# A change to a kernel

A Trainium2 kernel in raw Bass. Each change is traced through the code before it is run; then its result is given, and at the end why.

## The inputs

From the reference program:

~~~python
D_MODEL = 1024
BATCH = 1
SEQ = 128
DEPTH = 2
DEC_BATCH = 1
DEC_SEQ = 256
PAST_LEN = 128
GRID_W = 64
HEAD_DIM = 64
NA_HEADS = 4
NA_WIDTH = NA_HEADS * HEAD_DIM
NA_WIN_ROWS = 8
NA_WIN_COLS = 16
NA_QBLK_COLS = 16
NA_KBLK_COLS = NA_QBLK_COLS + NA_WIN_COLS
SC_WIDTH = 256
DA_HEADS = 4
DA_DIM = 64
DA_QK_WIDTH = 2 * DA_HEADS * DA_DIM
DA_V_WIDTH = DA_HEADS * 2 * DA_DIM
MIX_WIDTH = NA_WIDTH + SC_WIDTH + DA_V_WIDTH
IN_WIDTH = 3 * NA_WIDTH + 3 * SC_WIDTH + 2 * DA_QK_WIDTH + DA_V_WIDTH
IN_SPLITS = (NA_WIDTH, 2 * NA_WIDTH, 3 * NA_WIDTH,
             3 * NA_WIDTH + SC_WIDTH, 3 * NA_WIDTH + 2 * SC_WIDTH, 3 * NA_WIDTH + 3 * SC_WIDTH,
             3 * NA_WIDTH + 3 * SC_WIDTH + DA_QK_WIDTH, 3 * NA_WIDTH + 3 * SC_WIDTH + 2 * DA_QK_WIDTH)
QBLK = 128
ROPE_BASE = 10000.0
N_EXPERTS = 16
N_EXPERT_GROUPS = 4
EXPERTS_PER_GROUP = N_EXPERTS // N_EXPERT_GROUPS
TOP_K = 2
D_EXPERT = 256
DEEPNORM_ALPHA = (2 * DEPTH) ** 0.25
LN_EPS = 1e-5
def setup_inputs(seed: int = 0) -> dict:
    key = jax.random.key(seed)
    def nrm(i, shape, std):
        return jax.random.normal(jax.random.fold_in(key, i), shape, jnp.float32) * std
    D = D_MODEL
    return {
        "x_prompt": nrm(0, (BATCH, SEQ, D), 1.0),
        "x_sample": nrm(1, (DEC_BATCH, DEC_SEQ, D), 1.0),
        "cache_na_k": nrm(2, (DEC_BATCH, DEPTH, PAST_LEN, NA_HEADS, HEAD_DIM), 1.0),
        "cache_na_v": nrm(3, (DEC_BATCH, DEPTH, PAST_LEN, NA_HEADS, HEAD_DIM), 1.0),
        "cache_da_k": nrm(4, (DEC_BATCH, DEPTH, PAST_LEN, 2 * DA_HEADS, DA_DIM), 1.0),
        "cache_da_v": nrm(5, (DEC_BATCH, DEPTH, PAST_LEN, DA_HEADS, 2 * DA_DIM), 1.0),
        "c": nrm(6, (DEC_BATCH, D), 1.0),
        "c_ctx": nrm(7, (D,), 1.0),
        "w_mod": nrm(8, (DEPTH, D, 6 * D), 0.5 * D ** -0.5),
        "b_mod": nrm(9, (DEPTH, 6 * D), 0.02),
        "w_in": nrm(10, (DEPTH, D, IN_WIDTH), D ** -0.5),
        "na_rel_bias": nrm(11, (DEPTH, NA_HEADS, 2 * NA_WIN_ROWS - 1, 2 * NA_WIN_COLS - 1), 0.1),
        "sc_conv_w": nrm(12, (DEPTH, 3, SC_WIDTH), 3 ** -0.5),
        "sc_conv_b": nrm(13, (DEPTH, SC_WIDTH), 0.02),
        "da_lambda": nrm(14, (DEPTH, 4, DA_DIM), 0.1),
        "da_norm_g": 1.0 + nrm(15, (DEPTH, 2 * DA_DIM), 0.02),
        "w_out": nrm(16, (DEPTH, MIX_WIDTH, D), DEEPNORM_BETA * MIX_WIDTH ** -0.5),
        "ln1_g": 1.0 + nrm(17, (DEPTH, D), 0.02),
        "ln1_b": nrm(18, (DEPTH, D), 0.02),
        "w_router": nrm(19, (D, N_EXPERTS), D ** -0.5),
        "b_router": nrm(20, (N_EXPERTS,), 0.01),
        "moe_w1": nrm(21, (DEPTH, N_EXPERTS, D, D_EXPERT), D ** -0.5),
        "moe_w3": nrm(22, (DEPTH, N_EXPERTS, D, D_EXPERT), D ** -0.5),
        "moe_w2": nrm(23, (DEPTH, N_EXPERTS, D_EXPERT, D), DEEPNORM_BETA * D_EXPERT ** -0.5),
        "ln2_g": 1.0 + nrm(24, (DEPTH, D), 0.02),
        "ln2_b": nrm(25, (DEPTH, D), 0.02),
    }
def setup_inputs(seed=0):
    import zlib
    import numpy as np
    out = dict(_drawn_inputs(seed))
    spreads = {}
    factors = {'cache_na_k': 7.546,
     'cache_na_v': 6.631,
     'na_rel_bias': 64.0,
     'sc_conv_b': 30.94,
     'da_lambda': 4.216,
     'da_norm_g': 28.77,
     'b_router': 2.704}
    for name, (base, spread) in spreads.items():
        noise = np.random.default_rng([zlib.crc32(name.encode()), seed]).standard_normal(out[name].shape)
        drawn = base * np.exp(spread * noise) if base else spread * noise
        out[name] = __import__('jax').numpy.asarray(drawn.astype(out[name].dtype))
    for name, factor in factors.items():
        out[name] = (out[name] * factor).astype(out[name].dtype)
    return out
~~~

## The kernel

This version passes the check below. Parts that the changes do not touch are left out, as marked.

~~~python
from contextlib import ExitStack
import numpy as np
import concourse.bass as bass
from concourse import mybir
ALU = mybir.AluOpType
ACT = mybir.ActivationFunctionType
AX = mybir.AxisListType
F32 = mybir.dt.float32
BF16 = mybir.dt.bfloat16
U32 = mybir.dt.uint32
P = 128
D = 1024
KC = D // P
DEPTH = 2
TILES = 3
T = TILES * P
# ... lines 17 to 21 left out
E = 16
GROUPS = 4
# ... lines 24 to 29 stand in the diff
MOST = (BLOCKS * DEPTH + 2) * 256
SCALE = DH ** -0.5
# ... lines 32 to 34 left out
LEAD = 1024
RING = 8
# ... lines 37 to 43 stand in the diff
QCH = {"daq": 0, "naq": 4, "scc": 6, "scx": 8, "scb": 10}
PIECES = [("dav", 0), ("dav", 1), ("nav", 0), ("dak", 0), ("dak", 1), ("daq", 0), ("daq", 1),
# ... lines 46 to 58 left out
SLOT_BANK = {"A": 0, "B": 2, "C": 4, "D": 6, "E": 7}
# ... lines 60 to 83 left out
def psum_plan():
    jobs, at = [], 0
# ... lines 86 to 110 left out
    turn, plan = {s: 0 for s in SLOT_BANK}, {}
# ... lines 112 to 116 left out
def hybrid_step_kernel(nc, walls, experts_in, x_in, cond_in, cache_in, bias_in, conv_in, lam_in, lamc_in, gain_in,
                       ln_in, router_in, brouter_in, bmod_in, bmod1_in, const_in,
                       y_prompt, y_sample, new_na_k, new_na_v, new_da_k, new_da_v):
    plan, turns = psum_plan()
    mod_d = nc.dram_tensor("mod_rows", [2, 4, D], F32, kind="Internal").ap()
    h2_d = nc.dram_tensor("h2_rows", [T, D], F32, kind="Internal").ap()
    moe_d = nc.dram_tensor("moe_rows", [BLOCKS * P, D], F32, kind="Internal").ap()
    with ExitStack() as ctx:
        def sb(name, shape, dt=F32):
            return ctx.enter_context(nc.sbuf_tensor(name, shape, dt))
        def sem(name):
            return ctx.enter_context(nc.semaphore(name))
# ... lines 129 to 136 left out
        shared = sb("shared", [P, 7680])
# ... lines 138 to 183 left out
        gidx = sb("gidx", [P, COLS], U32)
        gcol = [sb(f"gcol{b}", [P, 1], U32) for b in range(2)]
        is_half = sb("is_half", [P, COLS], U32)
        ridx = sb("ridx", [P, 2, TILES], U32)
        tab = sb("tab", [P, N_TAB])
        tabu = sb("tabu", [P, N_TAB], U32)
        from_block = sb("from_block", [P, 2], U32)
        gates = sb("gates", [P, 2, TILES])
        psum = ctx.enter_context(nc.psum_tensor("psum", [P, 8, 512], F32))
        ident = const[:, C_ID:C_ID + P]
# ... lines 194 to 197 left out
        h2 = shared[:, 0:3072].rearrange("p (t d) -> p t d", t=TILES)
        mix = tail[:, 0:TILES * D].rearrange("p (c t) -> p c t", c=8)
        hT = act_b.rearrange("p (k t) -> p k t", k=KC)
        kT = shared[:, 0:3072].rearrange("p (c t) -> p c t", c=6)
# ... lines 202 to 213 stand in the diff
        full = {s: sem(f"full_{s}") for s in SLOT_BANK}
        free = {s: sem(f"free_{s}") for s in SLOT_BANK}
# ... lines 216 to 243 left out
        kind_ready = sem("kind_ready")
        up_in = [sem(f"up_in{q}") for q in range(BUFS)]
# ... lines 246 to 253 stand in the diff
        silu_step = sem("silu_step")
        pick_in = [sem(f"pick_in{i}") for i in range(6)]
# ... lines 256 to 259 left out
        def claim(eng, L, name):
            slot, turn = plan[name]
            eng.wait_ge(free[slot], L * turns[slot] + turn + 1)
        def produced(ins, name):
            ins.then_inc(full[plan[name][0]], 1)
        def await_product(eng, L, name):
            slot, turn = plan[name]
            eng.wait_ge(full[slot], L * turns[slot] + turn + 1)
        def read_out(ins, name):
            ins.then_inc(free[plan[name][0]], 1)
        def await_read(eng, L, name):
            slot, turn = plan[name]
            eng.wait_ge(free[slot], L * turns[slot] + turn + 2)
# ... lines 273 to 280 left out
        def chain(eng, done):
            at = [0]
# ... lines 283 to 285 left out
            def link(ins):
                at[0] += 1
                ins.then_inc(done, 1)
                eng.wait_ge(done, at[0])
# ... lines 290 to 292 left out
        hid2, silu2 = (v.rearrange("p (j f) -> p j f", j=2) for v in (hid, silu))
        psA, psB, psC, psD = (psum[:, 0:2, :].rearrange("p a b -> p (a b)"), psum[:, 2, :],
                              psum[:, 4:6, :].rearrange("p a b -> p (a b)"), psum[:, 6, :])
        psD_a, psD_g = (psD.rearrange("p (j v f) -> p j v f", j=2, v=2)[:, :, v, :] for v in range(2))
        passed = {e: sem(f"passed_{e}") for e in ("sp", "pe", "act", "pool")}
        def stop_here(eng, name):
            eng.sem_inc(passed[name], 1)
        block = ctx.enter_context(nc.Block())
        @block.sync
        def _(sp):
# ... lines 303 to 313 left out
            with sp.Fori(0, DEPTH) as L:
# ... lines 315 to 320 left out
                def fill(L, turn):
                    for s in range(RING):
                        sp.wait_ge(ring_free, L * ITEMS + turn * RING + (s + 1))
                        sp.dma_start(ring[:, s, :], walls[(L * ITEMS + RING) + turn * RING + s]).then_inc(arrived[s], 16)
# ... lines 325 to 330 left out
                def load_up(e, q):
                    sp.dma_start(expert_w[:, q * EXPERT:q * EXPERT + UP], experts_in[e, :, 0:UP]).then_inc(up_in[q], 16)
                def load_down(e, q):
                    sp.dma_start(expert_w[:, q * EXPERT + UP:(q + 1) * EXPERT], experts_in[e, :, UP:EXPERT])\
                        .then_inc(down_in[q], 16)
# ... lines 336 to 344 left out
                with sp.If(second % 2 > 0):
                    sp.wait_ge(xg_in[1], second // 2 * 16)
                    stop_here(sp, "sp")
                with sp.Else():
                    sp.wait_ge(xg_in[0], second // 2 * 16)
# ... lines 350 to 354 left out
                active = sp.value_load(tabu[0:1, T_ACTIVE:T_ACTIVE + 1], min_val=1, max_val=E)
                for r in range(2, E):
                    q = r % BUFS
                    e = expert(L, r)
                    if r >= BUFS:
                        used = sp.value_load(tabu[0:1, T_CODE + r - BUFS + 1:T_CODE + r - BUFS + 2],
                                             min_val=256, max_val=MOST) // 256
                        sp.wait_ge(up_full, used)
                        stop_here(sp, "sp")
                    with sp.If(active > r):
                        load_up(e, q)
                        if r >= BUFS:
                            sp.wait_ge(down_full, used)
                            stop_here(sp, "sp")
                        load_down(e, q)
                    with sp.Else():
                        if r >= BUFS:
                            sp.wait_ge(down_full, used)
                        sp.sem_inc(up_in[q], 16)
                        sp.sem_inc(down_in[q], 16)
        @block.tensor
        def _(pe):
# ... lines 377 to 526 left out
            def router(L, t):
                await_read(pe, L, ("h2T", t))
                claim(pe, L, ("logit", t))
                for k in range(KC):
# ... lines 531 to 538 stand in the diff
                        ins = pe.transpose(psA[:, k * P:(k + 1) * P],
                                           xg[b].rearrange("p (a k) -> p a k", k=KC)[:, :, k], ident)
                    ins.then_inc(xT_full, 1)
                with pe.If(i % 2 > 0):
                    transposed(1)
                with pe.Else():
                    transposed(0)
            def lead_rows(columns):
                for k in columns:
                    for t in range(TILES):
                        ins = pe.matmul(psA[:, k * P:(k + 1) * P],
# ... lines 550 to 564 stand in the diff
                        ins = pe.matmul(psD[HALF * j:HALF * j + HALF, 0:DE], xT[:, k * P:k * P + HALF],
# ... lines 566 to 579 stand in the diff
                for n in range(2):
                    for k in range(2):
                        ins = pe.matmul(psC[:, 512 * n:512 * n + 512], hidT[:, k * P:(k + 1) * P],
                                        w[:, UP + D * k + 512 * n:UP + D * k + 512 * n + 512],
                                        start=(k == 0), stop=(k == 1))
                ins.then_inc(down_full, 1)
            def down_half_block(after, w):
                pe.wait_ge(hidT_ready, after)
                pe.wait_ge(yo_ready, after)
                for k in range(2):
                    for n in range(2):
                        ins = pe.matmul(psC[HALF * n:HALF * n + HALF, 0:512], hidT[:, HALF * k:HALF * k + HALF],
                                        w[:, UP + D * k + 512 * n:UP + D * k + 512 * n + 512],
                                        start=(k == 0), stop=(k == 1), skip_group_check=True)
                ins.then_inc(down_full, 1)
            def expert_buffer(q):
# ... lines 596 to 649 stand in the diff
                pe.sem_inc(s, 1)
            pe.sem_inc(xT_full, 2)
# ... lines 652 to 655 left out
            with pe.Fori(0, DEPTH) as L:
# ... lines 657 to 718 left out
                stop_here(pe, "pe")
                first = pe.value_load(from_block[0:1, 0:1], min_val=1, max_val=BLOCKS * DEPTH + 1)
# ... lines 721 to 727 stand in the diff
                    pe.wait_ge(mod1_ready, L + 2)
                    stop_here(pe, "pe")
# ... lines 730 to 735 left out
                produced(ins, "index")
# ... lines 737 to 750 stand in the diff
            restart, link = chain(act, act_done)
            copy = ACT.Copy
            def pre_normalise(layer, t):
                act.wait_ge(pre_rstd, 3 * layer + t + 1)
                act.activation(xn[:, t, :], x[:, t, :], ACT.Identity, scale=lnv[:, 3 + t, 1:2],
# ... lines 756 to 766 left out
            def project_out(L, n):
# ... lines 768 to 774 left out
                elif piece in KCH:
                    ins = act.activation(kT[:, KCH[piece] + 2 * piece_half + part, 0:T], bank(name)[:, 0:T], copy)
                else:
                    ins = act.activation(qT[:, QCH[piece] + 2 * piece_half + part, :], bank(name)[:, 0:T], copy,
                                         scale=SCALE if piece in ("daq", "naq") else 1.0)
                read_out(ins, name)
# ... lines 781 to 790 stand in the diff
            modulate_first(0)
            with act.Fori(0, DEPTH) as L:
                restart()
                for kind, *rank in projection_order():
# ... lines 795 to 802 left out
                    elif kind == "cacheT":
                        act.wait_ge(lam_dot, 2 * L + 2)
                        act.activation(lams[:, 2:4], lams[:, 0:2], ACT.Exp).then_inc(lam_exp, 1)
# ... lines 806 to 881 left out
                def h2T_out(t):
# ... lines 883 to 887 left out
                    act.dma_start(h2_d[t * P:(t + 1) * P, :], h2[:, t, :]).then_inc(h2_stored, 16)
# ... lines 889 to 899 left out
                stop_here(act, "act")
# ... lines 901 to 981 stand in the diff
                    act.activation(fetched[2 * t], fetched[2 * t], copy, scale=gates[:, 0, t:t + 1]).then_inc(first_gated, 1)
                with act.If(L < DEPTH - 1):
# ... lines 984 to 991 left out
        def _(dve):
            restart, link = chain(dve, dve_done)
            tt, ts, stt = dve.tensor_tensor, dve.tensor_scalar, dve.scalar_tensor_tensor
# ... lines 995 to 999 left out
            def variance(n):
                link(dve.bn_aggr(mv[:, n % 3, :], stats[:, n % 3, :, :].rearrange("p a b -> p (a b)")))
                ts(lnv[:, n % 3, 0:1], mv[:, n % 3, 1:2], EPS, None, ALU.add).then_inc(stats_ready, 1)
            def pre_stats(t, layer):
# ... lines 1004 to 1007 left out
                dve.sem_inc(pre_full, 1)
                dve.bn_aggr(mv[:, 3 + t, :], stats[:, 3 + t, :, :].rearrange("p a b -> p (a b)")).then_inc(pre_mv, 1)
            def mod_out(L, v):
# ... lines 1011 to 1014 left out
                if v == 4:
                    link(stt(mrow[:, v - 2, :], bank(name)[:, 0:256], 1.0, mrow[:, v - 2, :], ALU.add, ALU.add))
                else:
                    link(tt(mrow[:, v - 2, :], bank(name)[:, 0:256], mrow[:, v - 2, :], ALU.add))
# ... lines 1019 to 1028 stand in the diff
            dve.wait_ge(cond_in_s, 16)
            dve.wait_ge(cond_exp, 1)
            link(ts(conds[:, 1, :, :], conds[:, 0, :, :], 1.0, None, ALU.add))
            link(dve.reciprocal(conds[:, 0, :, :], conds[:, 1, :, :]))
# ... lines 1033 to 1039 left out
            def first_mods_out(layer, b):
# ... lines 1041 to 1048 left out
                ts(modT[:, :, 1, :], modT[:, :, 1, :], 1.0, None, ALU.add).then_inc(mod1_ready, 1)
# ... lines 1050 to 1060 left out
            with dve.Fori(0, DEPTH) as L:
# ... lines 1062 to 1080 left out
                def conv(c):
# ... lines 1082 to 1088 left out
                    dve.sem_inc(mix_sc, 1)
# ... lines 1090 to 1106 left out
                def probabilities(i):
# ... lines 1108 to 1111 left out
                    if kind == "da":
# ... lines 1113 to 1116 left out
                        stt(p[:, 0, :], p[:, 1, :], c, p[:, 0, :], ALU.mult, ALU.add).then_inc(prob_ready, 1)
                    else:
# ... lines 1119 to 1121 left out
                        ts(p[:, 1, :], p[:, 1, :], r[:, 1:2], None, ALU.mult).then_inc(prob_ready, 1)
                def head_scale(h):
# ... lines 1124 to 1131 left out
                    dve.sem_inc(on_ready, 1)
# ... lines 1133 to 1152 left out
                def gain_bias(t, n):
                    centred(t, n, x[:, t, :], ln_b[:, 0, :])
                    link(scaled(L, n, x[:, t, :], ln_b[:, 1, :]))
                    dve.sem_inc(gained, 1)
# ... lines 1157 to 1218 left out
                dve.tensor_copy(from_block[:, 0:1], tab[:, T_FIRST:T_FIRST + 1]).then_inc(from_ready, 1)
# ... lines 1220 to 1246 left out
                def rows(ap, n):
# ... lines 1248 to 1257 left out
                halves, place, active = (rt[:, 11, E * n:E * n + E] for n in range(3))
                base, blocks, idle = (rt[:, 12, E * n:E * n + E] for n in range(3))
                code, half_last, half_at = (rt[:, 15, E * n:E * n + E] for n in range(3))
# ... lines 1261 to 1263 left out
                dve.tensor_reduce(from_block[:, 1:2], active, AX.X, ALU.min).then_inc(lead_ready, 1)
# ... lines 1265 to 1295 left out
                dve.sem_inc(sel_ready, 1)
# ... lines 1297 to 1307 left out
                dve.sem_inc(who_ready, 1)
# ... lines 1309 to 1317 left out
                link(stt(code, base, 4.0, blocks, ALU.mult, ALU.add))
                link(stt(halves, blocks, 1.0, half_last, ALU.mult, ALU.subtract))
                link(stt(code, code, 4.0, halves, ALU.mult, ALU.add))
                link(stt(halves, active, 1.0, half_last, ALU.mult, ALU.add))
# ... lines 1322 to 1327 stand in the diff
                link(tt(grid(0, E, E), grid(1, E, E), rows(code, E), ALU.mult))
                link(dve.tensor_reduce(code, grid(0, E, E), AX.X, ALU.add))
                link(tt(tab[:, T_CODE:T_CODE + E], code, idle, ALU.add))
                link(tt(grid(0, E, E), grid(1, E, E), rows(halves, E), ALU.mult))
# ... lines 1332 to 1334 left out
                dve.sem_inc(table_ready, 1)
                link(tt(half_at, base, blocks, ALU.add))
                link(tt(half_at, half_at, half_last, ALU.mult))
                link(tt(grid(0, COLS, E), rows(half_at, COLS), cols(num[:, 1:COLS + 1], E), ALU.is_equal))
                link(dve.memset(pair[:, 1, 0:1], 0.0))
                link(dve.tensor_reduce(pair[:, 1, 1:COLS + 1], grid(0, COLS, E), AX.X, ALU.add))
                link(stt(pair[:, 0, 0:COLS], pair[:, 1, 0:COLS], 2.0, pair[:, 1, 1:COLS + 1], ALU.mult, ALU.add))
# ... lines 1342 to 1365 stand in the diff
                    dve.wait_ge(pick_in[2 * t + 1], 16 * (L + 1))
                    link(stt(a, b, gates[:, 1, t:t + 1], a, ALU.mult, ALU.add))
# ... lines 1368 to 1379 left out
                dve.sem_inc(gates_ready, 1)
# ... lines 1381 to 1388 left out
        def _(pool):
# ... lines 1390 to 1393 left out
            def pre_rstd_of(layer, t):
# ... lines 1395 to 1400 left out
                pool.sem_inc(pre_rooted, 1)
# ... lines 1402 to 1419 left out
            pool.sem_inc(gcol_ready, 1)
            with pool.Fori(0, DEPTH) as L:
# ... lines 1422 to 1429 left out
                with pool.If(L < 1):
                    pool.wait_ge(ln_in_s, 16)
                    pool.wait_ge(roped, 8)
                    for q in range(3):
                        pool.dma_start(moe_d.rearrange("(b p) d -> p b d", p=P)[:, BLOCKS // 3 * q:BLOCKS // 3 * (q + 1), :],
                                       ln_b[:, 0:1, :].broadcast_to([P, BLOCKS // 3, D])).then_inc(filled, 16)
# ... lines 1436 to 1453 left out
                pool.wait_ge(h2_stored, 16 * 3 * (L + 1))
                pool.wait_ge(from_ready, L + 1)
# ... lines 1456 to 1462 stand in the diff
                                            bass.IndirectOffsetOnAxis(gidx[:, 1:2], 0)).then_inc(xg_in[b], 16)
                with pool.If(first % 2 > 0):
                    second_gather(0)
                with pool.Else():
                    second_gather(1)
# ... lines 1468 to 1499 stand in the diff
                        pool.indirect_dma_start(fetched[2 * t + a], None, moe_d[:, :],
                                                bass.IndirectOffsetOnAxis(ridx[:, a, t:t + 1], 0))\
# ... lines 1502 to 1542 left out
def _weights(w_mod, w_in, w_out):
    walls = np.empty((DEPTH * ITEMS, P, ITEM), np.float32)
    for l in range(DEPTH):
        at = RING + l * ITEMS
# ... lines 1547 to 1606 left out
~~~

## The check

Each version is built for the chip and then run in the instruction-level simulator with its race detector on. The run must end, and the outputs must be finite and agree with the reference within bounds. A version can fail by a data race, a semaphore race, a deadlock, NaN or inf, wrong values, a read of memory that it has not written, or a refusal by the build. The simulator fills memory that was never written with NaN and refuses most reads of bytes that still belong to an earlier tile.

## Change 1, to the kernel above

~~~diff
--- before.py
+++ after.py
@@ -24,6 +24,7 @@
 DE = 256
 HALF = 64
 BLOCKS = (2 * T - E) // P + E
+FEWEST = 2 * TILES
 EXPERT = 6144
 UP = 4096
 BUFS = 4
@@ -37,7 +38,7 @@
 ITEM = 2048
 N_MOD = 6
 W_IN0, MODS0, W_OUT0, NEXT0, ITEMS = 0, 12, 28, 32, 40
-T_FIRST, T_ACTIVE, T_COUNT, T_LAST, T_NONE, T_CODE, T_STOP, T_WHO = 0, 1, 2, 3, 4, 5, 21, 22
+T_FIRST, T_ACTIVE, T_COUNT, T_LAST, T_NEAR, T_CODE, T_STOP, T_WHO = 0, 1, 2, 3, 4, 5, 21, 22
 N_TAB = T_WHO + E
 COLS = BLOCKS + 1
 KCH = {"dak": 0, "nak": 4}
@@ -202,12 +203,12 @@
         qT = shared[:, 3072:7680].rearrange("p (c t) -> p c t", c=12)
         spare = v_sb[:, :, :].rearrange("p a b -> p (a b)")
         lead_eq = spare[:, 384:384 + 2 * TILES * P].rearrange("p (c s) -> p c s", c=2 * TILES)
-        xg = [spare[:, 1152:2176], shared[:, 3840:4864]]
+        xg = [spare[:, 1152:2176], shared[:, 3072:4096]]
         xT = shared[:, 1024:2048]
-        yo = [shared[:, 2048:3072], shared[:, 4864:5888], shared[:, 5888:6912]]
-        hid = shared[:, 3072:3328]
-        hidT = shared[:, 3328:3584]
-        silu = shared[:, 3584:3840]
+        hid = shared[:, 2048:2304]
+        hidT = shared[:, 2304:2560]
+        silu = shared[:, 2560:2816]
+        yo = [shared[:, 4096 + D * b:4096 + D * b + D] for b in range(3)]
         fetched = [shared[:, 1024 * i:1024 * i + 1024] for i in range(6)]
         arrived = [sem(f"arrived{s}") for s in range(RING)]
         ring_free = sem("ring_free")
@@ -246,8 +247,8 @@
         down_in = [sem(f"down_in{q}") for q in range(BUFS)]
         xg_in = [sem(f"xg_in{b}") for b in range(2)]
         gcol_ready = sem("gcol_ready")
-        xT_full, xT_ready, up_full, up_exp, hid_ready, hidT_full, hidT_ready, down_full, yo_ready = (
-            sem(n) for n in ("xT_full", "xT_ready", "up_full", "up_exp", "hid_ready", "hidT_full", "hidT_ready",
+        xT_full, xT_ready, up_full, up_tanh, hid_ready, hidT_full, hidT_ready, down_full, yo_ready = (
+            sem(n) for n in ("xT_full", "xT_ready", "up_full", "up_tanh", "hid_ready", "hidT_full", "hidT_ready",
                              "down_full", "yo_ready"))
         yo_out = [sem(f"yo_out{b}") for b in range(3)]
         filled = sem("filled")
@@ -531,8 +532,8 @@
                     ins = pe.matmul(bank(("logit", t))[:, 0:E], hT[:, k, t * P:(t + 1) * P], routw[:, k, :],
                                     start=(k == 0), stop=(k == KC - 1))
                 produced(ins, ("logit", t))
-            def tokens_T(L, i):
-                pe.wait_ge(xT_ready, i + L)
+            def tokens_T(i):
+                pe.wait_ge(xT_ready, i)
                 def transposed(b):
                     pe.wait_ge(xg_in[b], i // 2 * 16)
                     for k in range(KC):
@@ -550,15 +551,15 @@
                                         h2[:, t, :].rearrange("p (a k) -> p a k", k=KC)[:, :, k], lead_eq[:, t, :],
                                         start=(t == 0), stop=(t == TILES - 1), skip_group_check=True)
                 return ins
-            def up_full_block(L, i, w):
-                pe.wait_ge(xT_ready, i + L + 1)
+            def up_full_block(i, w):
+                pe.wait_ge(xT_ready, i + 1)
                 pe.wait_ge(hid_ready, i)
                 for k in range(KC):
                     ins = pe.matmul(psD, xT[:, k * P:(k + 1) * P], w[:, 2 * DE * k:2 * DE * k + 2 * DE],
                                     start=(k == 0), stop=(k == KC - 1))
                 ins.then_inc(up_full, 1)
-            def up_half_block(L, i, w):
-                pe.wait_ge(xT_ready, i + L + 1)
+            def up_half_block(i, w):
+                pe.wait_ge(xT_ready, i + 1)
                 pe.wait_ge(hid_ready, i)
                 for k in range(KC):
                     for j in range(2):
@@ -566,14 +567,11 @@
                                         w[:, 2 * DE * k + DE * j:2 * DE * k + DE * j + DE],
                                         start=(k == 0), stop=(k == KC - 1), skip_group_check=True)
                 ins.then_inc(up_full, 1)
-            def hidden_T_full(i):
+            def hidden_T(i):
                 pe.wait_ge(hid_ready, i + 1)
                 for k in range(2):
                     ins = pe.transpose(psB[:, k * P:(k + 1) * P], hid[:, k * P:(k + 1) * P], ident)
                 ins.then_inc(hidT_full, 1)
-            def hidden_T_half(i):
-                pe.wait_ge(hid_ready, i + 1)
-                pe.transpose(psB[:, 0:P], hid[:, 0:P], ident).then_inc(hidT_full, 1)
             def down_full_block(after, w):
                 pe.wait_ge(hidT_ready, after)
                 pe.wait_ge(yo_ready, after)
@@ -596,54 +594,62 @@
                 return expert_w[:, q * EXPERT:(q + 1) * EXPERT]
             def expert_code(turn, q):
                 return pe.value_load(tabu[0:1, bass.ds(turn * BUFS + (T_CODE + q), 1)], min_val=0, max_val=MOST)
-            def last_down(q, loads, end, after):
-                with pe.If(end > 0):
-                    pe.wait_ge(down_in[q], loads * 16)
-                    with pe.If(end > 1):
-                        down_half_block(after, expert_buffer(q))
-                    with pe.Else():
-                        down_full_block(after, expert_buffer(q))
-                    stop_here(pe, "pe")
-            def down_before(L, turn, q, code):
-                last_down((q - 1) % BUFS, L * (E // BUFS) + turn + (q > 0), code % 4, code // 256)
-            def up_first(L, turn, q, i, left):
-                pe.wait_ge(up_in[q % BUFS], (L * (E // BUFS) + turn + q // BUFS) * 16 + 16)
-                up_block(L, q % BUFS, i, left)
-            def up_block(L, q, i, left):
-                with pe.If(left > 0):
-                    up_full_block(L, i, expert_buffer(q))
+            def end_of(after, q, loads, half_block):
+                pe.wait_ge(down_in[q], loads * 16)
+                with pe.If(half_block > 0):
+                    down_half_block(after, expert_buffer(q))
                 with pe.Else():
-                    up_half_block(L, i, expert_buffer(q))
+                    down_full_block(after, expert_buffer(q))
                 stop_here(pe, "pe")
-            def rest(L, turn, q, code):
-                full_blocks, blocks, start = code // 16 % 4, code // 64 % 4, code // 256
+            def blocks_of(L, turn, q, code, end):
+                full_blocks, blocks, start, before = code // 16 % 4, code // 64 % 4, code // 256, code % 4
+                loads, w = L * (E // BUFS) + turn, expert_buffer(q)
+                pe.wait_ge(up_in[q], loads * 16 + 16)
                 with pe.Fori(0, blocks) as j:
                     i = start + j
-                    tokens_T(L, i + 1)
+                    with pe.If(before + j > 0):
+                        hidden_T(i - 1)
+                        with pe.If(full_blocks - j > 0):
+                            up_full_block(i, w)
+                        with pe.Else():
+                            up_half_block(i, w)
+                        stop_here(pe, "pe")
+                    with pe.If(end - i > 1):
+                        tokens_T(i + 1)
+                        stop_here(pe, "pe")
                     with pe.If(j > 0):
-                        pe.wait_ge(down_in[q], (L * (E // BUFS) + turn) * 16 + 16)
-                        down_full_block(i, expert_buffer(q))
+                        pe.wait_ge(down_in[q], loads * 16 + 16)
+                        down_full_block(i, w)
                     with pe.Else():
-                        down_before(L, turn, q, code)
+                        with pe.If(before > 0):
+                            end_of(i, (q - 1) % BUFS, loads + (q > 0), before // 2)
                         stop_here(pe, "pe")
-                    with pe.If(full_blocks - j > 0):
-                        hidden_T_full(i)
+                    stop_here(pe, "pe")
+            def places(L, turn, q, code, end):
+                following = expert_code(turn, q + 1) if q + 1 < BUFS else None
+                blocks_of(L, turn, q, code, end)
+                if q + 1 < BUFS:
+                    with pe.If(following // 4 % 4 > 0):
+                        places(L, turn, q + 1, following, end)
+                        stop_here(pe, "pe")
+            def finish(L, active):
+                code = pe.value_load(tabu[0:1, bass.ds(active + T_CODE, 1)], min_val=0, max_val=MOST)
+                after, half_block = code // 256, code % 4 // 2
+                at, loads = (active + (BUFS - 1)) % BUFS, L * (E // BUFS) + (active + (BUFS - 1)) // BUFS
+                hidden_T(after - 1)
+                with pe.If(at > 1):
+                    with pe.If(at > 2):
+                        end_of(after, 3, loads, half_block)
                     with pe.Else():
-                        hidden_T_half(i)
-                    with pe.If(blocks - j > 1):
-                        up_block(L, q, i + 1, full_blocks - j - 1)
-                    stop_here(pe, "pe")
-            def places(L, turn, q, code):
-                with pe.If(code // 4 % 4 > 0):
-                    up_first(L, turn, q, code // 256, code // 16 % 4)
-                    if q < BUFS:
-                        following = expert_code(turn, q + 1)
-                        rest(L, turn, q, code)
-                        places(L, turn, q + 1, following)
+                        end_of(after, 2, loads, half_block)
                     stop_here(pe, "pe")
                 with pe.Else():
-                    down_before(L, turn, q, code)
+                    with pe.If(at > 0):
+                        end_of(after, 1, loads, half_block)
+                    with pe.Else():
+                        end_of(after, 0, loads, half_block)
                     stop_here(pe, "pe")
+                stop_here(pe, "pe")
             for s in SLOT_BANK:
                 pe.sem_inc(free[s], 1)
             for s in (moe_done, up_full, hidT_full, down_full):
@@ -721,7 +727,7 @@
                 pe.wait_ge(lead_ready, L + 1)
                 stop_here(pe, "pe")
                 rows_of_lead = pe.value_load(from_block[0:1, 1:2], min_val=1, max_val=LEAD * E - 1) % LEAD
-                pe.wait_ge(xT_ready, first + L)
+                pe.wait_ge(xT_ready, first)
                 pe.wait_ge(lead_slots, L + 1)
                 lead_rows(range(KC // 2))
                 with pe.If(L < DEPTH - 1):
@@ -737,14 +743,18 @@
                 lead_rows(range(KC // 2, KC)).then_inc(xT_full, 1)
                 pe.wait_ge(up_in[0], L * (E // BUFS) * 16 + 16)
                 await_read(pe, L, "index")
-                up_block(L, 0, first, (rows_of_lead - 1) // HALF)
+                with pe.If((rows_of_lead - 1) // HALF > 0):
+                    up_full_block(first, expert_buffer(0))
+                with pe.Else():
+                    up_half_block(first, expert_buffer(0))
+                stop_here(pe, "pe")
                 pe.wait_ge(table_ready, L + 1)
                 stop_here(pe, "pe")
-                turns = (pe.value_load(tabu[0:1, T_ACTIVE:T_ACTIVE + 1], min_val=1, max_val=E) + (BUFS - 1)) // BUFS
-                with pe.Fori(0, turns) as turn:
-                    code, following = expert_code(turn, 0), expert_code(turn, 1)
-                    rest(L, turn, 0, code)
-                    places(L, turn, 1, following)
+                end = pe.value_load(tabu[0:1, T_LAST:T_LAST + 1], min_val=1, max_val=BLOCKS * DEPTH + 1)
+                active = pe.value_load(tabu[0:1, T_ACTIVE:T_ACTIVE + 1], min_val=1, max_val=E)
+                with pe.Fori(0, (active + (BUFS - 1)) // BUFS) as turn:
+                    places(L, turn, 0, expert_code(turn, 0), end)
+                finish(L, active)
                 pe.drain().then_inc(moe_done, 1)
         @block.scalar
         def _(act):
@@ -781,10 +791,10 @@
             act.dma_start(condv, cond_in).then_inc(cond_in_s, 16)
             act.wait_ge(cond_in_s, 16)
             act.activation(conds[:, 0, :, :], condv, ACT.Exp, scale=-1.0).then_inc(cond_exp, 1)
-            for s in (xT_ready, up_exp, hidT_ready):
+            for s in (xT_ready, up_tanh, hidT_ready):
                 act.sem_inc(s, 1)
             act.sem_inc(yo_ready, 2)
-            for b, n in enumerate((128, 128, 64)):
+            for b, n in enumerate((32, 32, 16)):
                 act.sem_inc(yo_out[b], n)
             act.sem_inc(state_out, 16)
             pre_normalise(0, 0)
@@ -901,81 +911,68 @@
                 first = act.value_load(from_block[0:1, 0:1], min_val=1, max_val=BLOCKS * DEPTH + 1)
                 act.wait_ge(h2_stored, 16 * 3 * (L + 1))
                 stop_here(act, "act")
-                act.wait_ge(xT_full, first + L + 2)
+                act.wait_ge(xT_full, first + 2)
                 act.wait_ge(up_full, first)
                 act.activation(xT, psA, copy).then_inc(xT_ready, 1)
                 act.wait_ge(table_ready, L + 1)
                 stop_here(act, "act")
-                count = act.value_load(tabu[0:1, T_COUNT:T_COUNT + 1], min_val=1, max_val=BLOCKS)
                 def tokens_out(i):
-                    act.wait_ge(xT_full, i + L + 2)
+                    act.wait_ge(xT_full, i + 2)
                     act.wait_ge(up_full, i)
                     act.activation(xT, psA, copy).then_inc(xT_ready, 1)
-                def block_kinds(j):
-                    kinds = act.value_load(is_half[0:1, bass.ds(j, 1)], min_val=0, max_val=3)
-                    return kinds % 2, kinds // 2
-                def up_exps(i, half_block):
-                    def exps_of(to, a):
-                        act.wait_ge(up_full, i + 1)
-                        act.wait_ge(hid_ready, i)
-                        act.activation(to, a, ACT.Exp, scale=-1.0).then_inc(up_exp, 1)
-                    with act.If(half_block > 0):
-                        exps_of(silu[:, 0:P], psD[:, 0:P])
+                def gate_tanh(i):
+                    act.wait_ge(up_full, i + 1)
+                    act.wait_ge(hid_ready, i)
+                    act.activation(silu2, psD_a, ACT.Tanh, scale=0.5).then_inc(up_tanh, 1)
+                def hidden_out(i):
+                    act.wait_ge(hidT_full, i + 1)
+                    act.wait_ge(down_full, i)
+                    act.activation(hidT, psB[:, 0:DE], copy).then_inc(hidT_ready, 1)
+                def block_out(after, j):
+                    rows = moe_d[bass.ds(j * P, HALF), :].rearrange("r (c n) -> c r n", c=2)
+                    def through(b):
+                        act.wait_ge(down_full, after)
+                        act.wait_ge(yo_out[b], after // 3 * 16 + 16)
+                        with act.If(half_block > 0):
+                            act.activation(yo[b][:, 0:512], psC[:, 0:512], copy).then_inc(yo_ready, 1)
+                            act.wait_ge(yo_ready, after + 1)
+                            act.dma_start(rows, yo[b][:, 0:512].rearrange("(c r) n -> c r n", c=2)).then_inc(yo_out[b], 16)
+                        with act.Else():
+                            act.activation(yo[b], psC, copy).then_inc(yo_ready, 1)
+                            act.wait_ge(yo_ready, after + 1)
+                            act.dma_start(moe_d[bass.ds(j * P, P), :], yo[b]).then_inc(yo_out[b], 16)
+                        stop_here(act, "act")
+                    half_block = act.value_load(is_half[0:1, bass.ds(j, 1)], min_val=0, max_val=3) % 2
+                    with act.If(after % 3 > 1):
+                        through(2)
                     with act.Else():
-                        exps_of(silu2, psD_a)
-                def hidden_out(i, half_block):
-                    def copied(n):
-                        act.wait_ge(hidT_full, i + 1)
-                        act.wait_ge(down_full, i)
-                        act.activation(hidT[:, 0:n], psB[:, 0:n], copy).then_inc(hidT_ready, 1)
-                    with act.If(half_block > 0):
-                        copied(P)
-                    with act.Else():
-                        copied(DE)
-                def block_out(after, j, half_block):
-                    def stored(n, strips):
-                        rows, width = P // strips, min(n, 512)
-                        def through(b):
-                            act.wait_ge(down_full, after)
-                            act.wait_ge(yo_out[b], after // 3 * 64 + 64)
-                            act.activation(yo[b][:, 0:n], psC[:, 0:n], copy).then_inc(yo_ready, 1)
-                            act.wait_ge(yo_ready, after + 1)
-                            for c in range(D // width):
-                                at = c * width if strips == 1 else 0
-                                top = 0 if strips == 1 else rows * c
-                                act.dma_start(moe_d[bass.ds(j * P, rows), width * c:width * c + width],
-                                              yo[b][top:top + rows, at:at + width]).then_inc(yo_out[b], 16)
-                            if strips < 4:
-                                act.sem_inc(yo_out[b], 32)
-                        with act.If(after % 3 > 1):
-                            through(2)
+                        with act.If(after % 3 > 0):
+                            through(1)
                         with act.Else():
-                            with act.If(after % 3 > 0):
-                                through(1)
-                            with act.Else():
-                                through(0)
-                            stop_here(act, "act")
-                    with act.If(half_block > 0):
-                        stored(512, 2)
-                    with act.Else():
-                        stored(D, 1)
+                            through(0)
+                        stop_here(act, "act")
                     stop_here(act, "act")
+                gate_tanh(first)
+                tokens_out(first + 1)
+                hidden_out(first)
+                gate_tanh(first + 1)
+                tokens_out(first + 2)
+                near = act.value_load(tabu[0:1, T_NEAR:T_NEAR + 1], min_val=FEWEST - 2, max_val=BLOCKS - 2)
                 act.wait_ge(kind_ready, L + 1)
                 stop_here(act, "act")
-                half_block, _ = block_kinds(0)
-                up_exps(first, half_block)
-                tokens_out(first + 1)
-                hidden_out(first, half_block)
-                with act.If(count > 1):
-                    with act.Fori(1, count) as j:
-                        half_block, before = block_kinds(j)
-                        up_exps(first + j, half_block)
-                        tokens_out(first + j + 1)
-                        block_out(first + j, j - 1, before)
-                        hidden_out(first + j, half_block)
-                    stop_here(act, "act")
-                half_block, _ = block_kinds(count - 1)
-                block_out(first + count, count - 1, half_block)
+                with act.Fori(0, near - 1) as k:
+                    i = first + k
+                    hidden_out(i + 1)
+                    block_out(i + 1, k)
+                    gate_tanh(i + 2)
+                    tokens_out(i + 3)
+                stop_here(act, "act")
+                hidden_out(first + near)
+                block_out(first + near, near - 1)
+                gate_tanh(first + near + 1)
+                hidden_out(first + near + 1)
+                block_out(first + near + 1, near)
+                block_out(first + near + 2, near + 1)
                 act.wait_ge(gates_ready, L + 1)
                 for t in range(TILES):
                     act.wait_ge(pick_in[2 * t], 16 * (L + 1))
@@ -1019,10 +1016,9 @@
                 dve.sem_inc(free[plan[name][0]], 1)
                 dve.sem_inc(mrow_ready, 1)
             link(dve.memset(tab[:, :], 1.0))
-            link(dve.memset(tab[:, T_NONE:T_NONE + 1], 0.0))
             dve.sem_inc(hid_ready, 1)
             dve.sem_inc(gained, 1)
-            dve.sem_inc(silu_step, 3)
+            dve.sem_inc(silu_step, 1)
             link(dve.memset(condT[:, :, :], 0.0))
             link(dve.memset(half[:, 0:3], -0.5))
             dve.memset(half[:, 3:4], EPS).then_inc(cond_ready, 1)
@@ -1322,6 +1318,7 @@
                 link(stt(code, code, 4.0, halves, ALU.mult, ALU.add))
                 link(ts(st[:, 6:7], tab[:, T_FIRST:T_FIRST + 1], 64.0, None, ALU.mult))
                 link(ts(code, code, st[:, 6:7], 4.0, ALU.add, ALU.mult))
+                link(ts(tab[:, T_NEAR:T_NEAR + 1], tab[:, T_COUNT:T_COUNT + 1], 2.0, None, ALU.subtract))
                 link(tt(tab[:, T_LAST:T_LAST + 1], tab[:, T_FIRST:T_FIRST + 1], tab[:, T_COUNT:T_COUNT + 1], ALU.add))
                 link(ts(tab[:, T_STOP:T_STOP + 1], tab[:, T_LAST:T_LAST + 1], 256.0, None, ALU.mult))
                 link(ts(idle, num[:, 0:E], tab[:, T_ACTIVE:T_ACTIVE + 1], tab[:, T_STOP:T_STOP + 1], ALU.is_ge, ALU.mult))
@@ -1342,24 +1339,14 @@
                 link(dve.tensor_copy(is_half[:, :], pair[:, 0, 0:COLS]))
                 dve.sem_inc(kind_ready, 1)
                 first = dve.value_load(tabu[0:1, T_FIRST:T_FIRST + 1], min_val=1, max_val=BLOCKS * DEPTH + 1)
-                count = dve.value_load(tabu[0:1, T_COUNT:T_COUNT + 1], min_val=1, max_val=BLOCKS)
+                count = dve.value_load(tabu[0:1, T_COUNT:T_COUNT + 1], min_val=FEWEST, max_val=BLOCKS)
                 with dve.Fori(0, count) as j:
                     i = j + first
-                    half_block = dve.value_load(is_half[0:1, bass.ds(j, 1)], min_val=0, max_val=3) % 2
-                    def gated(to, gate, a, g):
-                        dve.wait_ge(up_exp, i + 1)
-                        ts(gate, gate, 1.0, None, ALU.add).then_inc(silu_step, 1)
-                        dve.wait_ge(silu_step, i * 3 + 1)
-                        dve.reciprocal(gate, gate).then_inc(silu_step, 1)
-                        dve.wait_ge(silu_step, i * 3 + 2)
-                        tt(gate, gate, a, ALU.mult).then_inc(silu_step, 1)
-                        dve.wait_ge(silu_step, i * 3 + 3)
-                        dve.wait_ge(hidT_full, i)
-                        tt(to, gate, g, ALU.mult).then_inc(hid_ready, 1)
-                    with dve.If(half_block > 0):
-                        gated(hid[:, 0:P], silu[:, 0:P], psD[:, 0:P], psD[:, P:2 * P])
-                    with dve.Else():
-                        gated(hid2, silu2, psD_a, psD_g)
+                    dve.wait_ge(up_tanh, i + 1)
+                    stt(silu2, silu2, 1.0, psD_a, ALU.add, ALU.mult).then_inc(silu_step, 1)
+                    dve.wait_ge(silu_step, i + 1)
+                    dve.wait_ge(hidT_full, i)
+                    stt(hid2, silu2, 0.5, psD_g, ALU.mult, ALU.mult).then_inc(hid_ready, 1)
                 def combine(t):
                     a, b = fetched[2 * t], fetched[2 * t + 1]
                     dve.wait_ge(first_gated, 3 * L + t + 1)
@@ -1456,7 +1443,7 @@
                 stop_here(pool, "pool")
                 first = pool.value_load(from_block[0:1, 0:1], min_val=1, max_val=BLOCKS * DEPTH + 1)
                 def second_gather(b):
-                    pool.wait_ge(xT_full, first + L + 1)
+                    pool.wait_ge(xT_full, first + 1)
                     await_read(pool, L, "index")
                     stop_here(pool, "pool")
                     pool.indirect_dma_start(xg[b], None, h2_d[:, :],
@@ -1468,32 +1455,36 @@
                 pool.sem_inc(gcol_ready, 1)
                 pool.wait_ge(table_ready, L + 1)
                 stop_here(pool, "pool")
-                count = pool.value_load(tabu[0:1, T_COUNT:T_COUNT + 1], min_val=1, max_val=BLOCKS)
-                with pool.If(count > 1):
-                    with pool.Fori(2, count + 1) as j:
-                        i = j + first
-                        def gather(b):
-                            pool.tensor_copy(gcol[b][:, :], gidx[:, bass.ds(j, 1)]).then_inc(gcol_ready, 1)
-                            pool.wait_ge(gcol_ready, i)
-                            stop_here(pool, "pool")
-                            pool.indirect_dma_start(xg[b], None, h2_d[:, :],
-                                                    bass.IndirectOffsetOnAxis(gcol[b][:, 0:1], 0)).then_inc(xg_in[b], 16)
-                        pool.wait_ge(xT_full, i + L)
-                        with pool.If(i % 2 > 0):
-                            gather(1)
-                        with pool.Else():
-                            gather(0)
-                    stop_here(pool, "pool")
+                count = pool.value_load(tabu[0:1, T_COUNT:T_COUNT + 1], min_val=FEWEST, max_val=BLOCKS)
+                with pool.Fori(2, count + 1) as j:
+                    i = j + first
+                    def gather(b):
+                        pool.tensor_copy(gcol[b][:, :], gidx[:, bass.ds(j, 1)]).then_inc(gcol_ready, 1)
+                        pool.wait_ge(gcol_ready, i)
+                        stop_here(pool, "pool")
+                        pool.indirect_dma_start(xg[b], None, h2_d[:, :],
+                                                bass.IndirectOffsetOnAxis(gcol[b][:, 0:1], 0)).then_inc(xg_in[b], 16)
+                    pool.wait_ge(xT_full, i)
+                    with pool.If(i % 2 > 0):
+                        gather(1)
+                    with pool.Else():
+                        gather(0)
+                stop_here(pool, "pool")
                 with pool.If(L < DEPTH - 1):
                     pool.wait_ge(state_out, 64 * (L + 1) + 16)
                     stop_here(pool, "pool")
                     layer_loads(before_last(L) + 1)
-                pool.wait_ge(xT_ready, first + count + L + 1)
-                pool.wait_ge(yo_out[0], (first + count) // 3 * 64 + 128)
+                with pool.If((first + count) % 2 > 0):
+                    pool.wait_ge(xg_in[1], (first + count) // 2 * 16)
+                    stop_here(pool, "pool")
+                with pool.Else():
+                    pool.wait_ge(xg_in[0], (first + count) // 2 * 16)
+                    stop_here(pool, "pool")
+                pool.wait_ge(yo_out[0], (first + count) // 3 * 16 + 32)
                 stop_here(pool, "pool")
-                pool.wait_ge(yo_out[1], (first + count + 2) // 3 * 64 + 64)
+                pool.wait_ge(yo_out[1], (first + count + 2) // 3 * 16 + 16)
                 stop_here(pool, "pool")
-                pool.wait_ge(yo_out[2], (first + count + 1) // 3 * 64 + 64)
+                pool.wait_ge(yo_out[2], (first + count + 1) // 3 * 16 + 16)
                 stop_here(pool, "pool")
                 for t in range(TILES):
                     for a in range(2):
~~~

### Trace

1. Hunks, in order.
 - `FEWEST = 6`; `T_NONE` becomes `T_NEAR` (column 4).
 - `shared` is relaid: xT 1024:2048, hid 2048:2304, hidT 2304:2560, silu 2560:2816, xg[1] 3072:4096, yo 4096:7168.
 - `up_exp` becomes `up_tanh`.
 - `+ L` leaves the xT counts. Hidden transposes become one routine.
 - PE's expert loop is rewritten with `end_of`, `blocks_of`, `places`, `finish`; the down product lags one block.
 - Scalar start counts of `yo_out` become 32, 32, 16; its block loop is pipelined and half-block stores become one DMA.
 - `silu_step` starts at 1, `T_NEAR` is computed, and DVE uses two fused instructions.
 - Pool drops `If(count > 1)` and waits on `xg_in` and the new `yo_out` values.

2. Layout. h2 is 0:3072, so hid, hidT and silu now lie in it. Are they written before `lead_rows` finishes reading h2? The first writer is `gate_tanh(first)`, which waits for `up_full` at first+1. That up block follows all lead rows on PE and also needs xT_ready at first+1. ACT has already waited `h2_stored`. Thus silu is safe, and hid and hidT follow from it. The xg buffers, xT, hid and yo are disjoint; the last column used is 7168 of 7680.

3. xT counts, first=1. `xT_full` starts at 2 and lead makes 3, which meets `act.wait_ge(xT_full, first + 2)`. `xT_ready` goes 1 to 2, meeting `i + 1` for the up product. `tokens_T(2)` needs xT_ready 2 and xg_in[0] at 16. The last block skips it through `end - i > 1`, so with the lead's a layer makes count increments of `xT_full`. With count 10, first becomes 11 in layer 1 and lead raises xT_full to 2+10+1=13=first+2. Dropping `+ L` is consistent.

4. The gather of j=count is now never transposed. May it land over fetched[3] (3072:4096) or over v_sb later? Pool waits for `xg_in[(first+count)%2]` at `(first + count)//2*16`. Indices from 2 upward are each gathered once, so an index i of its parity brings the count to i//2*16 exactly. With F=11, odd indices 3,5,7,9,11 give 80=11//2*16. The wait covers it.

5. Gather reuse: index i waits `xT_full >= i`, meaning index i-2 was transposed, which itself waited for that buffer's DMA; where i-2 is first, it was made by `lead_rows`, and the last gather of the layer before is covered by Pool's `xg_in` wait of step 4. Across the layer edge, index 12 needs xT_full 12, so block 10 was transposed. No two DMAs of one xg semaphore are in flight together.

6. PE trips. At i=1, before=0 and j=0: no hidden transpose, tokens_T(2), no down. At i=2: hidden_T(1) needs hid_ready 2; up(2) needs xT_ready 3 and hid_ready 2; tokens_T(3); down(after=2) needs hidT_ready 2 and yo_ready 2 (initial value). At i=3: hidden_T(2) overwrites psB, whose copy was confirmed by the previous down's hidT_ready wait. The last block's down is in `finish`.

7. ACT against PE. Order: tanh(1), tokens(2), hidden(1), tanh(2), tokens(3); then k=0: hidden(2), block_out(2,0), tanh(3), tokens(4). hidden(2) needs hidT_full 3, which PE posts at i=3 after down(1); down(1) needs only hidden(1). No circle appears. For count=6 near is 4 and k runs 0 to 2: tokens reach block 6, the last. The tail emits tanh(6), hidden(5), hidden(6) and outputs 3, 4, 5. All six outputs are covered.

8. Is the least count really 6? There are 768 choices in blocks of 128, and rounding per expert only adds, so at least 6. `T_NEAR` follows use of an already written `T_COUNT`; max 19 agrees with BLOCKS=21. The copy into `tabu` is in left-out lines.

9. Codes. The code is 256·start + 64·blocks + 16·full + 4·(1+half), plus the predecessor's 1+half in the low two bits by the shifted add (partly left out). Before 2 gives `before // 2`=1, half; before 1 gives full. `finish` reads rank active; for active=16 that is column 21, T_STOP, in bounds. Its buffer (active+3)%4 and load count are right: active=5 gives at=0 and 2 loads. For j>0 the preceding block of the same expert is full, so `down_full_block` is right.

10. yo_out. after=2 uses buffer 2 and needs 16; after=3 needs 32; after=4 needs 32; after=5 needs 32=16+16. Final waits at F=11: buffer 0 gets 32+3·16=80 = 3·16+32; buffer 1 gets 32+3·16=80 = 13//3·16+16; buffer 2 gets 16+4·16=80 = 12//3·16+16. Fetches therefore follow every store.

11. DVE. `(tanh(a/2)+1)·a`, then ·0.5·g, is silu(a)·g. Each instruction takes one PSUM tensor and one SBUF tensor, as the Trainium skill's PSUM page requires. silu_step reaches i+1 after the first; hid waits hidT_full i; the next tanh waits hid_ready. psD has no two engines at once.

12. Half blocks: does reading all of psD fetch unwritten bytes? `up_half_block` writes columns 0:256 only, while tanh reads 256:384 and DVE reads 384:512 too. A first active expert of about 48 rows makes the very first block half, so these columns hold whatever slot D's earlier users left. The PSUM page says that clearing bits leaves data readable. The garbage goes to hid 128:256, then psB and hidT 128:256. `down_half_block` reads only hidT 0:128, so products stay right. Whether bank 6 was ever filled to column 512 is decided in left-out lines; finite stale values do no harm. This remains an open risk of an unwritten read.

13. Half store. Source `yo[b][:,0:512]` split `(c r) n -> c r n` has dim 0 stepping 64 partitions and dim 1 stepping one. The DMA page warns that a non-leading dim which steps whole partitions mis-addresses on the chip. Here, unlike the warned-of form, the two dims are in order and merge exactly to 128 consecutive partitions; the destination is c·512 + r·1024, matching down's strips (columns 512n on partitions 64n). Whether the builder merges is not printed. Read flat, the values are right; this is a second open risk.

14. SP's waits on up_full and down_full use the next rank's start; expert 0's last down runs in expert 1's first block, before expert 4 is needed. No deadlock there.

15. No printed line yields a certain fault: counts, loops and buffer lifetimes all close. The riskiest new access is psD 256:512 on half blocks, whose result is discarded by `hidT[:, HALF * k:HALF * k + HALF]`; the partition-split store follows. The forecast is a pass, with NaN or an unwritten read next likeliest and wrong values after.

Verdict before the run: it passes the check (chance of passing: 64 in 100).

### Result

The version was refused by the build.

~~~text
AssertionError: Cannot rearrange SBTensorHandle or PSumTensorHandle across different partitions
  line 759, in hybrid_step_kernel: @block.scalar
  line 966, in _: block_out(i + 1, k)
  line 947, in block_out: through(2)
  line 939, in through: act.dma_start(rows, yo[b][:, 0:512].rearrange("(c r) n -> c r n", c=2)).then_inc(yo_out[b], 16)
~~~

## Trying a fix

Step 13 named this store as a risk: line 939 splits the partitions of `yo[b][:, 0:512]` by `(c r) n -> c r n`, which the build refuses. Two 64-partition stores need no split; they post 32, so a full store, the start counts and all `yo_out` waits must count 32 per block.

~~~diff
--- before.py
+++ after.py
@@ -795,5 +795,5 @@
                 act.sem_inc(s, 1)
             act.sem_inc(yo_ready, 2)
-            for b, n in enumerate((32, 32, 16)):
+            for b, n in enumerate((64, 64, 32)):
                 act.sem_inc(yo_out[b], n)
             act.sem_inc(state_out, 16)
@@ -930,16 +930,18 @@
                     act.activation(hidT, psB[:, 0:DE], copy).then_inc(hidT_ready, 1)
                 def block_out(after, j):
-                    rows = moe_d[bass.ds(j * P, HALF), :].rearrange("r (c n) -> c r n", c=2)
                     def through(b):
                         act.wait_ge(down_full, after)
-                        act.wait_ge(yo_out[b], after // 3 * 16 + 16)
+                        act.wait_ge(yo_out[b], after // 3 * 32 + 32)
                         with act.If(half_block > 0):
                             act.activation(yo[b][:, 0:512], psC[:, 0:512], copy).then_inc(yo_ready, 1)
                             act.wait_ge(yo_ready, after + 1)
-                            act.dma_start(rows, yo[b][:, 0:512].rearrange("(c r) n -> c r n", c=2)).then_inc(yo_out[b], 16)
+                            for c in range(2):
+                                act.dma_start(moe_d[bass.ds(j * P, HALF), 512 * c:512 * c + 512],
+                                              yo[b][HALF * c:HALF * c + HALF, 0:512]).then_inc(yo_out[b], 16)
                         with act.Else():
                             act.activation(yo[b], psC, copy).then_inc(yo_ready, 1)
                             act.wait_ge(yo_ready, after + 1)
                             act.dma_start(moe_d[bass.ds(j * P, P), :], yo[b]).then_inc(yo_out[b], 16)
+                            act.sem_inc(yo_out[b], 16)
                         stop_here(act, "act")
                     half_block = act.value_load(is_half[0:1, bass.ds(j, 1)], min_val=0, max_val=3) % 2
@@ -1481,9 +1483,9 @@
                     pool.wait_ge(xg_in[0], (first + count) // 2 * 16)
                     stop_here(pool, "pool")
-                pool.wait_ge(yo_out[0], (first + count) // 3 * 16 + 32)
+                pool.wait_ge(yo_out[0], (first + count) // 3 * 32 + 64)
                 stop_here(pool, "pool")
-                pool.wait_ge(yo_out[1], (first + count + 2) // 3 * 16 + 16)
+                pool.wait_ge(yo_out[1], (first + count + 2) // 3 * 32 + 32)
                 stop_here(pool, "pool")
-                pool.wait_ge(yo_out[2], (first + count + 1) // 3 * 16 + 16)
+                pool.wait_ge(yo_out[2], (first + count + 1) // 3 * 32 + 32)
                 stop_here(pool, "pool")
                 for t in range(TILES):
~~~

Each store now slices consecutive partitions, so nothing is split. With first + count = 11, buffers 0, 1 and 2 all end at 160, exactly what the three Pool waits ask. The extra increment of a full block follows the form of the kernel before the change. The build stopped before any run, so a hidden fault may show: the half-block read of `psD` columns 256 to 511 is the likeliest, then a race in the new pipeline. A pass is still somewhat likelier. Chance of passing: 66 in 100.

The patched version passed the check.

The run confirms that the build accepts the two sliced stores and that the `yo_out` counts close in the simulator; the patched version was not run on a chip. The patch cures the fault for the check. It gives up the single DMA of a half block, rescales the `yo_out` counts and leaves the rest of the change in place. No other printed SBUF or PSUM `rearrange` splits dim 0. The rescaled counts were not tested alone. The try takes the printed `yo_out` waits for all of them; the left-out lines are not shown.

## Why change 1 failed

The rule that decides the case comes from the message: a `rearrange` of an `SBTensorHandle` or `PSumTensorHandle`, as `yo[b]` is in this raw Bass kernel, may not split its partition dim. That c and r together cover 128 consecutive partitions does not help, since the view itself is refused. Before the change the half-block store took each strip by a plain slice, `yo[b][top:top + rows, at:at + width]`, which keeps dim 0 whole.

On a chip. The build refuses this version, so no program exists and nothing reaches a chip.

The trace in hindsight. Step 13 reached the right line and the right feature, a split partition dim, but left it as "Whether the builder merges is not printed" and ranked it behind psD. The question was wrongly framed: the view was refused at `rearrange`, before any merging. The printed code keeps dim 0 whole in every other SBUF or PSUM rearrange shown, such as `"p (k t) -> p k t"`. The DMA page's advice to block with separate DMAs or on the DRAM side pointed the same way. Step 15's "No printed line yields a certain fault" is false, since line 939 is printed in the diff, and its forecast of a pass, with NaN next, omitted a refusal by the build.

Step 12's read of psD columns 256:512 on half blocks is unchanged in the patched version, which passed. Step 10's counts were right for the failing version; the patch rescales them. Step 13's "Read flat, the values are right" was not run. Its "unlike the warned-of form" has no support on the DMA page: r is a non-leading dim that steps a whole partition, which is the condition that page warns of.

To carry over. When a change adds a `rearrange` of an SBUF or PSUM view, for instance to merge per-strip stores into one DMA, check whether it splits the partition dim: the builder refused `(c r) n -> c r n` on SBUF here, though the two parts were consecutive.
